# A change to a kernel

A Trainium2 kernel in raw Bass. Each change is traced through the code before it is run; then its result is given, and at the end why.

## The inputs

From the reference program:

~~~python
D_MODEL = 1024
BATCH = 1
SEQ = 1024
DEPTH = 1
CTX_LEN = 256
GRID_W = 64
N_HEADS = 16
N_KV_HEADS = 4
HEAD_DIM = 64
Q_GROUP = N_HEADS // N_KV_HEADS
WINDOW = 128
BLOCK = 128
N_FOURIER_GROUPS = 4
FOURIER_GROUP_DIM = 128
FOURIER_WIDTH = N_FOURIER_GROUPS * FOURIER_GROUP_DIM
D_FF = 2816
ROPE_BASE = 10000.0
AXIS_ROT_DIM = HEAD_DIM // 2
N_MOD = 9
RMS_EPS = 1e-6
NEG_INF = -1e30
ATTN_Q_W = N_HEADS * HEAD_DIM
ATTN_KV_W = N_KV_HEADS * HEAD_DIM
Q_OFF = 0
K_OFF = Q_OFF + ATTN_Q_W
V_OFF = K_OFF + ATTN_KV_W
U_OFF = V_OFF + ATTN_KV_W
GA_OFF = U_OFF + FOURIER_WIDTH
GF_OFF = GA_OFF + D_MODEL
D_IN = GF_OFF + D_MODEL
kernel_name = "hybrid_dit_window_gqa_fnet_macaron"
_drawn_inputs = setup_inputs
def setup_inputs(seed: int = 0) -> dict:
    key = jax.random.key(seed)
    ks = jax.random.split(key, 24)
    f32 = jnp.float32
    def dense(k, shape, fan_in, gain=1.0):
        return jax.random.normal(k, shape, f32) * (gain * fan_in ** -0.5)
    def gain_vec(k, shape):
        return 1.0 + 0.05 * jax.random.normal(k, shape, f32)
    return {
        "x": jax.random.normal(ks[0], (BATCH, SEQ, D_MODEL), f32),
        "c": jax.random.normal(ks[1], (BATCH, D_MODEL), f32),
        "ctx": jax.random.normal(ks[2], (BATCH, CTX_LEN, D_MODEL), f32),
        "c_ctx": jax.random.normal(ks[3], (D_MODEL,), f32),
        "w_ada": dense(ks[4], (DEPTH, D_MODEL, N_MOD * D_MODEL), D_MODEL, 0.5),
        "b_ada": 0.02 * jax.random.normal(ks[5], (DEPTH, N_MOD * D_MODEL), f32),
        "g_ffn1": gain_vec(ks[6], (DEPTH, D_MODEL)),
        "w_ffn1_in": dense(ks[7], (DEPTH, D_MODEL, 2 * D_FF), D_MODEL),
        "w_ffn1_out": dense(ks[8], (DEPTH, D_FF, D_MODEL), D_FF),
        "g_mix": gain_vec(ks[9], (DEPTH, D_MODEL)),
        "w_in": dense(ks[10], (DEPTH, D_MODEL, D_IN), D_MODEL),
        "attn_sink": 0.5 * jax.random.normal(ks[11], (DEPTH, N_HEADS), f32),
        "w_attn_branch": dense(ks[12], (DEPTH, ATTN_Q_W, D_MODEL), ATTN_Q_W),
        "w_fourier_branch": dense(ks[13], (DEPTH, FOURIER_WIDTH, D_MODEL), FOURIER_WIDTH),
        "w_out": dense(ks[14], (DEPTH, D_MODEL, D_MODEL), D_MODEL),
        "g_ffn2": gain_vec(ks[15], (DEPTH, D_MODEL)),
        "w_ffn2_in": dense(ks[16], (DEPTH, D_MODEL, 2 * D_FF), D_MODEL),
        "w_ffn2_out": dense(ks[17], (DEPTH, D_FF, D_MODEL), D_FF),
        "g_final": gain_vec(ks[18], (D_MODEL,)),
    }
def setup_inputs(seed=0):
    import zlib
    import numpy as np
    out = dict(_drawn_inputs(seed))
    spreads = {}
    factors = {'ctx': 4.984,
     'b_ada': 3.753,
     'g_ffn1': 7.214,
     'g_mix': 8.0,
     'attn_sink': 8.0,
     'g_ffn2': 7.734}
    for name, (base, spread) in spreads.items():
        noise = np.random.default_rng([zlib.crc32(name.encode()), seed]).standard_normal(out[name].shape)
        drawn = base * np.exp(spread * noise) if base else spread * noise
        out[name] = __import__('jax').numpy.asarray(drawn.astype(out[name].dtype))
    for name, factor in factors.items():
        out[name] = (out[name] * factor).astype(out[name].dtype)
    return out
~~~

## The kernel

This version passes the check below. Parts that the changes do not touch are left out, as marked.

~~~python
from contextlib import ExitStack
import concourse.bass as bass
from concourse import mybir
ACT = mybir.ActivationFunctionType
ALU = mybir.AluOpType
AX = mybir.AxisListType
F32 = mybir.dt.float32
R32 = mybir.dt.float32r
P = 128
D = 1024
KD = D // P
SEQ, CTX = 1024, 256
NT = 512
# ... lines 14 to 17 left out
NB = SEQ // P
NKT = (SEQ + CTX) // P
NG = 4
# ... lines 21 to 28 left out
PAN_KV = PAN_FOU + NG + NB
# ... lines 30 to 33 left out
PAN_END = PAN_FFN2 + 6 * NPAIR
FIL_FFN1 = 1
FIL_FOU = FIL_FFN1 + 36 * NPAIR
FIL_KV = FIL_FOU + (2 + NB) * NG + NB - 1 + NG
FIL_ATT = FIL_KV + 18
# ... lines 39 to 45 stand in the diff
def build(nc, T):
    with ExitStack() as ctx:
        base = 16512
        def at(name, off, shape, dt=F32):
            return nc.alloc_sbuf_tensor_at(name, shape, dt, offset=base + off)
        def sem(name):
            return ctx.enter_context(nc.semaphore(name))
        HH, HL = 0, 32768
        RING = 65536
        CON = RING + 6 * 4096
        POOL = CON + 6272
# ... lines 57 to 59 left out
        whi = [at(f"whi{s}", RING + (2 + s) * 4096, [P, D], R32) for s in range(2)]
        wlo = [at(f"wlo{s}", RING + (4 + s) * 4096, [P, D], R32) for s in range(2)]
# ... lines 62 to 65 left out
        gateT = at("gateT", c, [P, 3, KD, 2]); c += 192
# ... lines 67 to 69 left out
        ones = at("ones", c, [P, P]); c += 512
        ident = at("ident", c, [P, P]); c += 512
        identR = at("identR", c, [P, P], R32); c += 512
        mask_f = at("mask_f", c, [P, 2, P]); c += 1024
        maskR = at("maskR", c, [P, 2, P], R32); c += 1024
        altR = at("altR", c, [P, 2], R32); c += 32
        alt_f = at("alt_f", c, [P, 2]); c += 32
        sink_f = at("sink_f", c, [P, 16, 2]); c += 128
        sink_r = at("sink_r", c, [P, 16]); c += 64
        sinkH = at("sinkH", c, [P, 16, 2], R32); c += 128
        sinkL = at("sinkL", c, [P, 16, 2], R32); c += 128
        rows = at("rows", c, [NROW, P]); c += 512
        assert c <= POOL, c - POOL
        x_lat = at("x_lat", POOL, [P, KD, SEQ])
        x_ctx = at("x_ctx", POOL + 32768, [P, KD, CTX])
        Ch = at("Ch", POOL + 40960, [P, KD, CTX], R32)
        Cl = at("Cl", POOL + 49152, [P, KD, CTX], R32)
        NRM = POOL + 57344
        sq = [at(f"sq{s}", NRM + 2048 * s, [P, NT]) for s in range(2)]
# ... lines 89 to 94 stand in the diff
        rstd = [at(f"rstd{b}", GB + 32768 + 2048 * b, [P, NT]) for b in range(3)]
        x_in = at("x_in", HH, [P, NKT, D])
        ada = [at(f"ada{s}", GB + 4096 * s, [P, D]) for s in range(8)]
        adaH = whi + [at(f"adaH{s}", HL + 8192 + 4096 * s, [P, D], R32) for s in range(2)]
        adaL = wlo + [at(f"adaL{s}", HL + 16384 + 4096 * s, [P, D], R32) for s in range(2)]
        mod_row = at("mod_row", NRM, [4, D])
        condS = at("condS", NRM + 12288, [P, KD, 4], R32)
        pick = at("pick", NRM + 12544, [4, 2])
        xcH = at("xcH", POOL, [P, NG, NB, 2 * P], R32)
        xcL = at("xcL", GB + 8192, [P, NG, NB, 2 * P], R32)
        chan_f = at("chan_f", POOL + 32768, [P, 2 * P])
        chanH = at("chanH", POOL + 33792, [P, 2 * P], R32)
        chanL = at("chanL", POOL + 34816, [P, 2 * P], R32)
# ... lines 108 to 115 stand in the diff
        sinT = at("sinT", ROPE + 4096, [P, SEQ])
        swp = [at(f"swp{s}", ROPE + 8192 + 2048 * s, [P, NT]) for s in range(2)]
        rot = [at(f"rot{s}", ROPE + 12288 + 2048 * s, [P, NT]) for s in range(2)]
        kH = [at(f"kH{s}", POOL + 2048 * s, [P, NT], R32) for s in range(2)]
        kL = [at(f"kL{s}", POOL + 4096 + 2048 * s, [P, NT], R32) for s in range(2)]
        vT = [at(f"vT{s}", POOL + 8192 + 5120 * s, [P, NKT, P]) for s in range(2)]
        vS = [at(f"vS{s}", POOL + 18432 + 10240 * s, [P, 2, NKT, 2, HEAD], R32) for s in range(2)]
        o = POOL
        keyH = at("keyH", o, [P, SEQ + CTX], R32); o += 5120
        keyL = at("keyL", o, [P, SEQ + CTX], R32); o += 5120
# ... lines 126 to 154 left out
        mergedH = [Yh[:, k, :] for k in range(YK)] + [at(f"YhE{k}", POOL + 32768 + 8192 * k, [P, SEQ], R32)[:, :] for k in range(2)]
        mergedL = [Yl[:, k, :] for k in range(YK)] + [at(f"YlE{k}", POOL + 36864 + 8192 * k, [P, SEQ], R32)[:, :] for k in range(2)]
        oT = at("oT", HH, [P, KD, SEQ])
        orow = [at(f"orow{s}", HL + 4096 * s, [P, D]) for s in range(2)]
        ps = ctx.enter_context(nc.psum_tensor("ps", [P, 8, NT], F32))
        x_scr = nc.dram_tensor("x_scr", [P, KD, SEQ], F32).ap()
        f_scr = nc.dram_tensor("f_scr", [NG, 2, P, SEQ], R32).ap()
# ... lines 162 to 164 left out
        rows_in = sem("rows_in"); const_in = sem("const_in")
        x_tile_in = [sem(f"x_tile_in{t}") for t in range(NKT)]
        ones_set = sem("ones_set"); consts_set = sem("consts_set")
        cols_set = sem("cols_set"); cond_set = sem("cond_set")
        x_turned = sem("x_turned"); x_even = sem("x_even"); x_odd = sem("x_odd")
        ada_in = [sem(f"ada_in{s}") for s in range(8)]
        ada_used = sem("ada_used"); mod_set = sem("mod_set"); ada_hi = sem("ada_hi"); ada_lo = sem("ada_lo"); row_out = sem("row_out"); mod_turned = sem("mod_turned"); ident_in = sem("ident_in"); gain_set = sem("gain_set")
        panel_in = [sem(f"panel_in{s}") for s in range(2)]
        panel_hi = sem("panel_hi"); panel_split = sem("panel_split"); psum_filled = sem("psum_filled")
        def norm_sems(j):
            return {n: sem(f"n{j}_{n}") for n in ("sq", "ss", "rms", "rstd", "t", "hi", "lo")}
        def ffn_sems(j):
            return {n: sem(f"f{j}_{n}") for n in ("silu", "prod", "ghi", "glo", "acc")}
        N1, N2, N3, N4 = (norm_sems(j) for j in range(1, 5))
# ... lines 179 to 185 stand in the diff
        key_in = sem("key_in"); val_in = sem("val_in"); q_hi = sem("q_hi"); q_lo = sem("q_lo")
        qk_done = sem("qk_done"); max_set = sem("max_set"); exp_set = sem("exp_set"); rsum_set = sem("rsum_set")
        prob_set = sem("prob_set"); pt_turned = sem("pt_turned"); pt_hi = sem("pt_hi"); pt_lo = sem("pt_lo")
        pv_done = sem("pv_done"); o_low = sem("o_low"); o_out = sem("o_out")
        a_hi = sem("a_hi"); a_lo = sem("a_lo")
        fou_in = sem("fou_in"); att_in = sem("att_in"); att_in_late = sem("att_in_late"); sgf = sem("sgf"); yf = sem("yf"); sga = sem("sga"); ya = sem("ya"); ysum = sem("ysum")
        y_hi = sem("y_hi"); y_lo = sem("y_lo"); x_back = sem("x_back")
        x_res = sem("x_res")
        o_turned = sem("o_turned"); o_even = sem("o_even"); o_odd = sem("o_odd"); stored = [sem(f"stored{s}") for s in range(2)]
        CREDIT = [(panel_split, 2), (F1["silu"], 3), (F1["prod"], 3), (F1["glo"], 3), (F1["acc"], 4),
                  (F2["silu"], 2), (F2["prod"], 2), (F2["glo"], 2), (F2["acc"], 4),
# ... lines 197 to 210 left out
        def _(sp):
            sp.dma_start(rows[ROW_B:ROW_C, :], T["b_ada"].rearrange("(r n) -> r n", n=P)).then_inc(rows_in, 16)
            for r, name in ((ROW_C, "c"), (ROW_CCTX, "c_ctx"), (ROW_G1, "g_ffn1"), (ROW_GM, "g_mix"),
                            (ROW_G2, "g_ffn2"), (ROW_GF, "g_final")):
                sp.dma_start(rows[r:r + KD, :], T[name].rearrange("(r n) -> r n", n=P)).then_inc(rows_in, 16)
            sp.dma_start(ident[:, :], T["ident"]).then_inc(ident_in, 16)
            for t in range(NKT):
                src = T["x"][t * P:(t + 1) * P, :] if t < NB else T["ctx"][(t - NB) * P:(t - NB + 1) * P, :]
                sp.dma_start(x_in[:, t, :], src).then_inc(x_tile_in[t], 16)
            def ada_load(m, k):
                sp.dma_start(ada[k][:, :], T["w_ada"][k * P:(k + 1) * P, bass.ds(m, D)]).then_inc(ada_in[k], 16)
# ... lines 222 to 235 left out
            def ffn_load(j, p0):
                win, wout = chunks(w_in[j]), chunks(w_out[j])
                with sp.Fori(0, NPAIR) as i:
# ... lines 239 to 243 left out
                    for half in range(2):
                        load(half, i * 6 + (p0 + 4 + half + 1), raw[half][:, :].rearrange("p (f n) -> p f n", f=2),
                             lambda at, half=half: wout[:, bass.ds(at, 2), half * NT:(half + 1) * NT], i * 2)
            ffn_load(1, PAN_FFN1)
            win = chunks(T["w_in"])
            for g in range(NG):
                load(g % 2, PAN_FOU + g + 1, k3(raw[g % 2]), lambda at, g=g: win[:, :, U_OFF + g * P:U_OFF + (g + 1) * P], 0)
            for n in range(NB):
                load(n % 2, PAN_FOU + NG + n + 1, raw[n % 2][:, :], lambda at, n=n: T["dft_pos"][n * P:(n + 1) * P, :], 0)
# ... lines 253 to 256 left out
            def key_load(g):
                for z, part in enumerate((keyH, keyL)):
                    for h in range(2):
                        sp.dma_start(part[HEAD * h:HEAD * (h + 1), :].bitcast(F32), k_scr[z, g * HEAD:(g + 1) * HEAD, :].bitcast(F32)).then_inc(key_in, 16)
            def val_load(g):
                sp.dma_start(val[:, :, :].rearrange("p t n -> p (t n)").bitcast(F32), v_scr[:, g, :].bitcast(F32)).then_inc(val_in, 16)
            att_load(0)
            att_load(1)
            for s in range(2):
                sp.wait_ge(k_saved[s], 32 * 3)
            sp.wait_ge(v_saved, 32)
            sp.wait_ge(v_lo, 6)
            key_load(0)
            val_load(0)
            att_load(2)
            att_load(3)
            wf, wa, wo = chunks(T["w_fourier_branch"]), chunks(T["w_attn_branch"]), chunks(T["w_out"])
            def fou_gate_load(d, z=0):
# ... lines 275 to 281 stand in the diff
                    att_load(j + 4)
                if j == 2 * NKV - 2:
                    fou_gate_load(0)
                if j == 2 * NKV - 1:
                    fou_load(0)
                    sp.wait_ge(q_lo, 8 * NKV)
                    sp.dma_start(fouL[:, :, :].bitcast(F32), f_scr[:, 1, :, :].rearrange("g p n -> p g n").bitcast(F32)).then_inc(fou_in, 16)
                if j % 2 and j + 1 < 2 * NKV:
                    sp.wait_ge(qk_done, 2 * NB * (j + 1))
                    key_load(j // 2 + 1)
                    sp.wait_ge(pv_done, 1 + NB * (j + 1))
                    val_load(j // 2 + 1)
                sp.wait_ge(a_lo, 2 * j + 2)
                for z, part in enumerate((aH, aL)):
                    sp.dma_start(a_scr[j, z, :, :].bitcast(F32), part[:, :].bitcast(F32)).then_inc(a_saved, 16)
            with sp.Fori(0, KD - 1) as d:
                fou_gate_load(d, 1)
                fou_load(d, 1)
            with sp.Fori(0, KD // 2) as i:
                for n in range(2):
                    load(n, i * 2 + (PAN_MRG + 2 * KD + n + 1), k3(raw[n]), lambda at: win[:, :, bass.ds(at, P)], i * (2 * P) + (GA_OFF + n * P))
            with sp.Fori(0, KD // 2) as i:
                for n in range(2):
                    load(n, i * 2 + (PAN_MRG + 3 * KD + n + 1), k3(raw[n]), lambda at: wa[:, :, bass.ds(at, P)], i * (2 * P) + n * P)
            with sp.Fori(0, KD // 2) as i:
# ... lines 307 to 309 left out
            for t in range(NB):
                sp.wait_ge(o_even, t + 1)
                sp.wait_ge(o_odd, t + 1)
                sp.dma_start(T["out"][t * P:(t + 1) * P, :], orow[t % 2][:, :]).then_inc(stored[t % 2], 16)
            for s in range(2):
                sp.wait_ge(stored[s], 16 * NB // 2)
        @block.tensor
        def _(pe):
            pe.wait_ge(rows_in, 7 * 16)
            pe.wait_ge(ident_in, 16)
            pe.transpose(ps[:, 6, 0:NROW], rows[:, :], ident[0:NROW, 0:NROW]).then_inc(psum_filled, 1)
            for t in range(NKT):
                pe.wait_ge(x_tile_in[t], 16)
                for half in range(2):
                    if t >= 2:
                        pe.wait_ge(x_odd if half else x_even, t - 1)
                    for k in range(4):
                        kk = half * 4 + k
                        mm = pe.transpose(ps[:, 2 * (t % 2) + half, k * P:(k + 1) * P], x_in[:, t, kk * P:(kk + 1) * P], ident[:, :])
                    mm.then_inc(x_turned, 1)
# ... lines 330 to 337 left out
            def three(out, lh, ll, rh, rl, start, stop):
                pe.matmul(out, lh, rh, start=start, stop=False)
                pe.matmul(out, lh, rl, start=False, stop=False)
                return pe.matmul(out, ll, rh, start=False, stop=stop)
            def project(bank, s, hi, lo, t0, n, nk=KD, waits={}):
                for k in range(nk):
                    rh, rl = (t[k][:, t0:t0 + n] if isinstance(t, list) else t[:, k, t0:t0 + n] for t in (hi, lo))
                    if k in waits:
                        pe.wait_ge(*waits[k])
                    mm = three(ps[:, bank, 0:n], whi[s][:, k * P:(k + 1) * P], wlo[s][:, k * P:(k + 1) * P],
                               rh, rl, k == 0, k == nk - 1)
                mm.then_inc(psum_filled, 1)
            def ffn_mm(S, blocks, p0, NS):
                nb = len(blocks)
                with pe.Fori(0, NPAIR) as i:
                    for fl in range(2):
                        for half in range(2):
                            s = 2 * fl + half
                            pe.wait_ge(panel_split, i * 6 + (2 + p0 + s + 1))
                            for b, (_, hi, lo, t0, n, _, _) in enumerate(blocks):
                                pe.wait_ge(NS["lo"], KD * (b + 1))
                                pe.wait_ge(S["prod" if half else "silu"], i * (2 * nb) + (fl * nb + b + 1))
                                if half and fl == 0:
                                    pe.wait_ge(S["acc"], i * (8 * nb) + 4)
                                project(3 * half + b, s % 2, hi, lo, t0, n)
                    for half in range(2):
                        pe.wait_ge(panel_split, i * 6 + (2 + p0 + 4 + half + 1))
                        for b, (_, _, _, _, n, _, g0) in enumerate(blocks):
# ... lines 366 to 375 stand in the diff
            pe.wait_ge(cols_set, 1)
            norm_mm(N1, ALL)
            pe.wait_ge(cond_set, 4)
            pe.wait_ge(N1["rms"], 3)
            def ada_mm(m, k):
# ... lines 381 to 383 left out
                for half in range(2):
                    w = slice(half * NT, (half + 1) * NT)
                    pe.matmul(ps[0:4, 4 + half, :], condS[:, k, :], adaH[k % 4][:, w], start=(k == 0), stop=False)
                    mm = pe.matmul(ps[0:4, 4 + half, :], condS[:, k, :], adaL[k % 4][:, w], start=False, stop=(k == KD - 1))
                mm.then_inc(ada_used, 1)
            def ada_turn(m):
                pe.wait_ge(row_out, m * 2)
                pe.wait_ge(mod_set, m)
                for d in range(KD):
                    mm = pe.matmul(ps[:, 7, 2 * d:2 * d + 2], mod_row[:, d * P:(d + 1) * P], pick[:, :],
                                   start=(d == 0), stop=True, skip_group_check=True)
                mm.then_inc(mod_turned, 1)
# ... lines 396 to 435 left out
            for n in range(NB):
                pe.wait_ge(panel_split, 2 + PAN_FOU + NG + n + 1)
                st, sp_ = n == 0, n == NB - 1
                for g in range(NG):
# ... lines 440 to 446 left out
                    for z in range(2):
                        mm = three(ps[:, 2 * g + z, :], xcH[:, g, n, z * P:(z + 1) * P], xcL[:, g, n, z * P:(z + 1) * P],
                                   whi[n % 2][:, z * NT:(z + 1) * NT], wlo[n % 2][:, z * NT:(z + 1) * NT], st, sp_)
                    if st:
                        mm = alternating()
                    if sp_ or g == NG - 1:
                        mm.then_inc(psum_filled, 1)
            for n in range(4):
                pe.wait_ge(panel_split, 2 + PAN_KV + n + 1)
                for b, (_, hi, lo, t0, m, _, _) in enumerate(ALL):
                    pe.wait_ge(N2["lo"], KD * (b + 1))
                    bank = 3 * (n % 2) + b
                    if n < 2:
                        pe.wait_ge(f_sum, bank // 2 + 1)
                    else:
                        pe.wait_ge(rot_set, 3 * (n - 2) + b + 1)
                    project(bank, n % 2, hi, lo, t0, m)
            pe.wait_ge(f_sum, NG)
            for e in range(6):
                vc, g0 = e // 3, 4 * (e % 3)
# ... lines 467 to 469 left out
                for t in range(min(4, NKT - g0)):
                    mm = pe.transpose(ps[:, 6 + e % 2, t * P:(t + 1) * P], vT[vc][:, g0 + t, :], ident[:, :])
                mm.then_inc(psum_filled, 1)
            pe.wait_ge(v_lo, 6)
            def q_part(pj, b, bank, k0, k1):
                s = pj % 2
                for k in range(k0, k1):
                    mm = three(ps[:, bank, :], whi[s][:, k * P:(k + 1) * P], wlo[s][:, k * P:(k + 1) * P],
                               Hh[:, k, b * NT:(b + 1) * NT], Hl[:, k, b * NT:(b + 1) * NT], k == 0, k == KD - 1)
                if k1 == KD:
                    mm.then_inc(psum_filled, 1)
            def scores(g, pj, b, h):
                keys = KEYS[b]
                loc = len(keys) - 2
                if h == 0:
                    pe.wait_ge(q_lo, g * 8 + (pj * 4 + (b // 4 + 1) * 2))
                pe.wait_ge(exp_set, g * (4 * NB) + ((pj * NB + b) * 2 + h + 1))
# ... lines 487 to 509 stand in the diff
                    return
                if e == 0:
                    pe.wait_ge(prob_set, g * (4 * NB) + ((pl * NB + b) * 2 + 2))
                tiles = [(t, h) for t in range(len(KEYS[b])) for h in range(2)]
                pe.wait_ge(pt_lo, g * (2 * NGROUP) + (pl * NGROUP + GROUP0[b] + e + 1))
                for z, (t, h) in enumerate(tiles[4 * e:4 * e + 4]):
                    mm = pe.matmul(ps[:, 4 + (GROUP0[b] + e) % 2, z * P:(z + 1) * P], pr[b % 2][h][:, t * P:(t + 1) * P], dg[b % 2][h][:, :],
                                   start=(z == 0), stop=True, skip_group_check=True)
                mm.then_inc(pt_turned, 1)
            def mix(g, pl, b):
                keys = KEYS[b]
# ... lines 521 to 524 left out
                for t, kt in enumerate(keys):
                    pe.matmul(ps[:, 7, 0:2 * P], val[:, kt, :], ptH[b % 2][:, t * 2 * P:(t + 1) * 2 * P], start=(t == 0), stop=False)
                    mm = pe.matmul(ps[:, 7, 0:2 * P], val[:, kt, :], ptL[b % 2][:, t * 2 * P:(t + 1) * 2 * P],
                                   start=False, stop=(t == len(keys) - 1))
                mm.then_inc(pv_done, 1)
            def pair(g, pl, last):
                fill = {0: (0, 0, 3), 1: (0, 3, 6), 2: (0, 6, 8), 4: (1, 0, 2), 5: (1, 2, 4), 6: (1, 4, 6), 7: (1, 6, 8)}
                for b in range(NB):
# ... lines 533 to 547 left out
                    if b in fill and not last:
                        half, k0, k1 = fill[b]
# ... lines 550 to 607 left out
            for t in range(NB):
                pe.wait_ge(N4["t"], KD * (t // 4 + 1))
                for half in range(2):
                    if t >= 2:
                        pe.wait_ge(o_odd if half else o_even, t - 1)
                    for k in range(4):
                        kk = half * 4 + k
                        mm = pe.transpose(ps[:, 2 * (t % 2) + half, k * P:(k + 1) * P], oT[:, kk, t * P:(t + 1) * P], ident[:, :])
                    mm.then_inc(o_turned, 1)
        @block.scalar
        def _(act):
# ... lines 619 to 647 left out
            def ffn_act(S, blocks, p0, f0, last=False):
                nb = len(blocks)
                def body(i, final=False):
                    filled = [0, nb, 2 * nb, 3 * nb, 4 * nb, 8 * nb]
                    for s in range(6):
                        if not (final and s == 5):
                            split_hi((s + 1) % 2, i * 48 + 16 * ((p0 + s + 1) // 2 + 1), i * (12 * nb) + (f0 + filled[s]))
                        fl = s // 2
                        for b, (_, _, _, _, n, _, g0) in enumerate(blocks):
                            if s in (0, 2):
                                act.wait_ge(psum_filled, i * (12 * nb) + (f0 + filled[s] + b + 1))
                                act.wait_ge(S["glo"], i * (2 * nb) + (fl * nb + b + 1))
                                act.activation(act_t[:, g0:g0 + n], ps[:, b, 0:n], ACT.Silu).then_inc(S["silu"], 1)
                            if s in (1, 3):
                                act.wait_ge(S["prod"], i * (2 * nb) + (nb + fl * nb + b + 1))
                                act.activation(gH[:, fl, g0:g0 + n], act_t[:, g0:g0 + n], ACT.Copy).then_inc(S["ghi"], 1)
# ... lines 664 to 670 left out
            def ada_split(m, k):
# ... lines 672 to 674 left out
                act.activation(adaH[k % 4][:, :], ada[k][:, :], ACT.Copy).then_inc(ada_hi, 1)
            def row_copy(m):
                act.wait_ge(ada_used, m * KD)
                act.wait_ge(mod_turned, m)
                act.activation(mod_row[:, 0:NT], ps[0:4, 4, :], ACT.Copy).then_inc(row_out, 1)
            for k in range(KD):
                ada_split(0, k)
# ... lines 682 to 688 stand in the diff
            row_copy(NMOD)
            act.wait_ge(gain_set, 1)
            norm_act(N1, ALL, 0)
            ffn_act(F1, ALL, PAN_FFN1, FIL_FFN1)
            act.wait_ge(F1["acc"], 4 + 24 * NPAIR)
# ... lines 694 to 699 left out
            def u_out(g):
                for b in range(2):
                    act.wait_ge(psum_filled, FIL_FOU + (2 + NB) * max(g - 1, 0) + 2 * (g > 0) + b + 1)
                    act.activation(uH[g % 2][:, b * NT:(b + 1) * NT], ps[:, 2 * (g % 2) + b, :], ACT.Copy).then_inc(u_hi, 1)
            def xc_out(g):
                for n in range(NB):
                    act.wait_ge(psum_filled, FIL_FOU + 4 + (2 + NB) * g - 2 * (g == NG - 1) + n + 1)
                    act.activation(xcH[:, g, n, :], ps[:, 4 + n % 4, 0:2 * P], ACT.Copy).then_inc(xc_hi, 1)
            fou_split(1, 0)
            u_out(0)
            act.wait_ge(chan_in, 16)
            act.activation(chanH[:, :], chan_f[:, :], ACT.Copy).then_inc(chan_hi, 1)
# ... lines 712 to 722 left out
            for n in range(NB - 1):
                fou_split(NG + n + 2, (2 + NB) * NG + n + 1)
            for g in range(NG):
                act.wait_ge(psum_filled, FIL_FOU + (2 + NB) * NG + NB - 1 + g + 1)
                if g > 0:
# ... lines 728 to 736 stand in the diff
                    z = 3 * n + b
                    if n < 2:
                        act.wait_ge(rot_set, z + 1)
                        if z >= 2:
                            act.wait_ge(k_saved[z % 2], 32 * (z // 2))
                        act.activation(kH[z % 2][:, 0:m], rot[z % 2][:, 0:m], ACT.Copy).then_inc(k_hi, 1)
                    else:
                        act.wait_ge(psum_filled, FIL_KV + z + 1)
                        act.activation(vT[n - 2][:, g0 // P:(g0 + m) // P, :], ps[:, 3 * (n % 2) + b, 0:m].rearrange("p (t n) -> p t n", n=P),
                                       ACT.Copy).then_inc(v_out, 1)
            for e in range(6):
                vc, g0 = e // 3, 4 * (e % 3)
                w = min(4, NKT - g0)
                act.wait_ge(psum_filled, FIL_KV + 12 + e + 1)
                act.activation(vS[vc][:, :, g0:g0 + w, 0, :], ps[:, 6 + e % 2, 0:w * P].rearrange("p (t v e) -> p v t e", v=2, e=HEAD),
                               ACT.Copy).then_inc(v_hi, 1)
# ... lines 753 to 755 left out
            def queries(g, pj, b):
                act.wait_ge(rot_set, g * 4 + (6 + 2 * pj + b + 1))
                for h in range(2):
                    r = slice(HEAD * h, HEAD * (h + 1))
                    act.activation(qS[pj % 2][h][r, b * NT:(b + 1) * NT], rot[b][r, :], ACT.Copy, scale=HEAD ** -0.5).then_inc(q_hi, 1)
# ... lines 761 to 766 left out
            def turned_hi(g, pl, b, e):
# ... lines 768 to 771 left out
                act.activation(ptH[b % 2][:, NT * e:NT * e + w], ps[:, 4 + (GROUP0[b] + e) % 2, 0:w], ACT.Copy).then_inc(pt_hi, 1)
            def low_out(g, pl, b):
                act.wait_ge(pv_done, g * (2 * NB) + (1 + pl * NB + b + 1))
                act.activation(oLow[b % 2][:, :, :], ps[HEAD:P, 7, 0:2 * P].rearrange("p (h n) -> p h n", h=2), ACT.Copy).then_inc(o_low, 1)
# ... lines 776 to 858 left out
        def _(dve):
            dve.memset(ones[:, :], 1.0).then_inc(ones_set, 1)
            dve.memset(epsT[:, :], EPS)
            dve.wait_ge(psum_filled, 1)
            dve.tensor_copy(cols[:, :], ps[:, 6, 0:NROW]).then_inc(cols_set, 1)
# ... lines 864 to 867 left out
            def split_lo(s, n):
                dve.wait_ge(panel_hi, n)
                dve.tensor_tensor(wlo[s][:, :], raw[s][:, :], whi[s][:, :].bitcast(F32), ALU.subtract).then_inc(panel_split, 1)
# ... lines 871 to 874 left out
            def norm_dve(S, blocks, j, last=False):
                for b, (x, hi, lo, t0, n, c, _) in enumerate(blocks):
                    dve.wait_ge(S["rstd"], b + 1)
                    def low(k):
                        dve.wait_ge(S["hi"], b * KD + k + 1)
                        dve.scalar_tensor_tensor(lo[:, k, t0:t0 + n], tn[k % 2][:, 0:n], modT[:, 3 * j, k, c:c + 1],
                                                 hi[:, k, t0:t0 + n].bitcast(F32), ALU.add, ALU.subtract).then_inc(S["lo"], 1)
                    for k in range(KD):
                        gain = cols[:, ROW_GF + k:ROW_GF + k + 1] if last else gainT[:, j, k, c:c + 1]
                        dst = oT[:, k, t0:t0 + n] if last else tn[k % 2][:, 0:n]
                        if not last and b * KD + k >= 2:
                            dve.wait_ge(S["lo"], b * KD + k - 1)
                        dve.scalar_tensor_tensor(dst, x[:, k, t0:t0 + n], gain, rstd[b][:, 0:n], ALU.mult, ALU.mult).then_inc(S["t"], 1)
# ... lines 888 to 891 left out
            def ffn_dve(S, blocks, p0, f0, j, last=False):
                nb = len(blocks)
                def body(i, final=False):
                    filled = [0, nb, 2 * nb, 3 * nb, 4 * nb, 8 * nb]
                    for s in range(6):
                        if not (final and s == 5):
# ... lines 898 to 917 stand in the diff
                if last:
                    body(NPAIR - 1, True)
            dve.wait_ge(cond_set, 3)
            dve.tensor_tensor(condS[:, :, 2:4], cond[:, :, :], condS[:, :, 0:2].bitcast(F32), ALU.subtract)
            dve.wait_ge(ident_in, 16)
            dve.tensor_tensor(pick[:, :], ident[0:4, 0:2], ident[0:4, 2:4], ALU.add).then_inc(cond_set, 1)
            norm_dve_rstd(N1, ALL)
            def ada_split(m, k):
                dve.wait_ge(ada_hi, m * KD + (k + 1))
                dve.tensor_tensor(adaL[k % 4][:, :], ada[k][:, :], adaH[k % 4][:, :].bitcast(F32), ALU.subtract).then_inc(ada_lo, 1)
# ... lines 928 to 931 left out
            def mod_add(m):
                dve.wait_ge(mod_turned, m + 1)
                dve.tensor_tensor(modT[:, bass.ds(m - 1, 1), :, :], ps[:, 7, 0:2 * KD].rearrange("p (a d s) -> p a d s", a=1, s=2),
                                  cols[:, bass.ds((m - 1) * KD, KD)].unsqueeze(1).unsqueeze(3).to_broadcast([P, 1, KD, 2]), ALU.add).then_inc(mod_set, 1)
            for k in range(KD):
                ada_split(0, k)
# ... lines 938 to 944 stand in the diff
            split_lo(0, 1)
            row_copy(NMOD)
            mod_add(NMOD)
            dve.wait_ge(mod_set, NMOD + 1)
            for j, r in enumerate((ROW_G1, ROW_GM, ROW_G2)):
                for s in range(2):
                    dve.scalar_tensor_tensor(gainT[:, j, :, s], modT[:, 3 * j + 1, :, s], 1.0, cols[:, r:r + KD], ALU.add, ALU.mult)
                last = dve.tensor_scalar(gateT[:, j, :, :], modT[:, 3 * j + 2, :, :], 1.0 if j == 1 else 0.5, None, ALU.mult)
# ... lines 953 to 958 left out
            dve.tensor_copy(identR[:, :], ident[:, :])
            dve.tensor_copy(maskR[:, :, :], mask_f[:, :, :])
            dve.tensor_copy(altR[:, :], alt_f[:, :]).then_inc(consts_set, 1)
            dve.memset(sink_f[:, :, 1:2], NEG)
            dve.tensor_copy(sink_f[:, :, 0], sink_r[:, :]).then_inc(cols_set, 1)
            dve.wait_ge(cols_set, 2)
# ... lines 965 to 970 stand in the diff
            norm_dve(N2, ALL, 1)
            dve.wait_ge(x_saved, 16)
            def u_low(g):
                for b in range(2):
                    dve.wait_ge(u_hi, g * 2 + b + 1)
                    w = slice(b * NT, (b + 1) * NT)
                    dve.tensor_tensor(uL[g % 2][:, w], ps[:, 2 * (g % 2) + b, :], uH[g % 2][:, w].bitcast(F32), ALU.subtract).then_inc(u_lo, 1)
            def xc_low(g):
                for n in range(NB):
                    dve.wait_ge(xc_hi, g * NB + n + 1)
                    dve.tensor_tensor(xcL[:, g, n, :], ps[:, 4 + n % 4, 0:2 * P], xcH[:, g, n, :].bitcast(F32), ALU.subtract).then_inc(xc_lo, 1)
# ... lines 982 to 985 left out
            dve.wait_ge(chan_hi, 1)
            dve.tensor_tensor(chanL[:, :], chan_f[:, :], chanH[:, :].bitcast(F32), ALU.subtract).then_inc(chan_lo, 1)
# ... lines 988 to 998 left out
            for n in range(NB - 1):
                fou_split(NG + n + 2)
            for g in range(NG):
                dve.wait_ge(fb_out, g + 1)
                if g > 0:
                    dve.wait_ge(f_lo, g)
                dve.tensor_tensor(fT[:, 1:NT], ps[:, 2 * g, 1:NT], fB[:, 1:NT], ALU.subtract)
                dve.tensor_tensor(fT[:, SEQ - 1:NT:-1], ps[:, 2 * g, 1:NT], fB[:, 1:NT], ALU.add)
# ... lines 1007 to 1013 stand in the diff
                    dve.stream_shuffle(swp[z % 2][:, 0:n], ps[:, s, 0:n], [i ^ 1 for i in range(32)]).then_inc(swapped, 1)
                    return by_cos
                return dve.tensor_copy(rot[z % 2][:, 0:n], ps[:, s, 0:n])
            dve.wait_ge(rope_in, 32)
            for n in range(4):
# ... lines 1019 to 1021 left out
                for b, (_, _, _, t0, m, _, _) in enumerate(ALL):
                    z = 3 * n + b
                    dve.wait_ge(psum_filled, FIL_KV + z + 1)
                    if z >= 2:
                        dve.wait_ge(k_lo, z - 1)
                    if b < 2:
                        rotate(3 * n + b, z, t0, m, True)
                        dve.wait_ge(cos_mul, 2 * n + b + 1)
                        dve.wait_ge(sin_mul, 2 * n + b + 1)
                        dve.tensor_tensor(rot[z % 2][:, 0:m], rot[z % 2][:, 0:m], swp[z % 2][:, 0:m], ALU.add).then_inc(rot_set, 1)
                    else:
                        rotate(3 * n + b, z, t0, m, False).then_inc(rot_set, 1)
                    dve.wait_ge(k_hi, z + 1)
                    dve.tensor_tensor(kL[z % 2][:, 0:m], rot[z % 2][:, 0:m], kH[z % 2][:, 0:m].bitcast(F32), ALU.subtract).then_inc(k_lo, 1)
            for e in range(6):
                vc, g0 = e // 3, 4 * (e % 3)
                w = min(4, NKT - g0)
                dve.wait_ge(v_hi, e + 1)
                dve.tensor_tensor(vS[vc][:, :, g0:g0 + w, 1, :], ps[:, 6 + e % 2, 0:w * P].rearrange("p (t v e) -> p v t e", v=2, e=HEAD),
                                  vS[vc][:, :, g0:g0 + w, 0, :].bitcast(F32), ALU.subtract).then_inc(v_lo, 1)
# ... lines 1042 to 1044 left out
            def q_rotate(g, pj, b, bank):
                dve.wait_ge(psum_filled, g * 4 + (FIL_ATT + 2 * pj + b + 1))
                rotate(bank, b, b * NT, NT, True)
            def q_add(g, pj, b):
                dve.wait_ge(cos_mul, g * 4 + (4 + 2 * pj + b + 1))
                dve.wait_ge(sin_mul, g * 4 + (4 + 2 * pj + b + 1))
                dve.tensor_tensor(rot[b][:, :], rot[b][:, :], swp[b][:, :], ALU.add).then_inc(rot_set, 1)
# ... lines 1052 to 1169 left out
            with dve.Fori(0, KD // 2) as i:
                for n in range(2):
                    split_lo((n + 1) % 2, i * 2 + (PAN_OUT + n + 2))
                    for b in range(2):
                        dve.wait_ge(psum_filled, i * 4 + (FIL_OUT + 2 * n + b + 1))
# ... lines 1175 to 1177 left out
                        dve.scalar_tensor_tensor(xd, ps[:, 4 + 2 * n + b, :], gt, xd, ALU.mult, ALU.add).then_inc(x_res, 1)
# ... lines 1179 to 1191 left out
        def _(pool):
            for z, (s, n) in enumerate(CREDIT):
                pool.memset(dummy[:, z:z + 1], 0.0).then_inc(s, n)
            def freed(saved, free, i, col):
                pool.wait_ge(saved, i * 32 + 32)
                pool.wait_ge(free, i + 1)
                pool.tensor_tensor(dummy[:, col:col + 1], dummy[:, 0:1], dummy[:, 0:1], ALU.add).then_inc(free, 1)
            pool.wait_ge(F1["acc"], 4 + 24 * NPAIR)
            pool.dma_start(x_scr, x_lat[:, :, :]).then_inc(x_saved, 16)
            pool.dma_start(cosT[:, :], T["rope_cos"]).then_inc(rope_in, 16)
            pool.dma_start(sinT[:, :], T["rope_sin"]).then_inc(rope_in, 16)
            pool.wait_ge(N2["lo"], 3 * KD)
            pool.dma_start(chan_f[:, :], T["dft_chan"]).then_inc(chan_in, 16)
# ... lines 1205 to 1211 stand in the diff
            for n in range(2):
                for b, (_, _, _, t0, m, _, g0) in enumerate(ALL):
                    z = 3 * n + b
                    if b < 2:
                        pool.wait_ge(swapped, 2 * n + b + 1)
                        sine(z, m, t0)
                    pool.wait_ge(k_lo, z + 1)
                    for q, part in enumerate((kH, kL)):
                        pool.dma_start(k_scr[q, n * P:(n + 1) * P, g0:g0 + m], part[z % 2][:, 0:m]).then_inc(k_saved[z % 2], 16)
# ... lines 1221 to 1230 left out
            def diagonal(g, pj, b, h):
                pool.wait_ge(rsum_set, g * (4 * NB) + ((pj * NB + b) * 2 + h + 1))
                z = slice(2 * (b % 2) + h, 2 * (b % 2) + h + 1)
                pool.tensor_tensor(dg[b % 2][h][:, :], ident[:, :], rsum[:, z].to_broadcast([P, P]), ALU.mult).then_inc(prob_set, 1)
# ... lines 1235 to 1313 left out
~~~

## The check

Each version is built for the chip and then run in the instruction-level simulator with its race detector on. The run must end, and the outputs must be finite and agree with the reference within bounds. A version can fail by a data race, a semaphore race, a deadlock, NaN or inf, wrong values, a read of memory that it has not written, or a refusal by the build. The simulator fills memory that was never written with NaN and refuses most reads of bytes that still belong to an earlier tile. The race detector takes semaphore waits and drains, with what follows from them, as order. Queue order serves between TensorE's matmuls and transposes, except in the row-tile case below; on another engine it does not order a compute instruction's write after an earlier compute instruction's read, whatever the distance. It also counts as data races, when nothing orders them, two engines on one PSUM bank and 32-partition quadrant, reads included; two matmuls from different row tiles of one tiling mode into one bank and quadrant; and two Pool instructions in which different Q7 cores both read or both write the same 16 partitions, the cores being counted from each operand's start partition. A wait on an engine's compute instruction covers its earlier compute instructions. Most reads of SBUF or PSUM bytes last written under another tensor's name are refused, padding included.

## Change 1, to the kernel above

~~~diff
--- before.py
+++ after.py
@@ -39,7 +39,7 @@
 FIL_MRG = FIL_ATT + 4 * NKV
 FIL_OUT = FIL_MRG + 8 * KD
 FIL_FFN2 = FIL_OUT + 2 * KD
-KEYS = [[k for k in (b - 1, b, b + 1) if 0 <= k < NB] + [NB, NB + 1] for b in range(NB)]
+KEYS = [[b - 1, b + 1, NB, NB + 1, b] if 0 < b < NB - 1 else sorted([b, 1 if b == 0 else b - 1]) + [NB, NB + 1] for b in range(NB)]
 GROUPS = [-(-2 * len(k) // 4) for k in KEYS]
 GROUP0 = [sum(GROUPS[:b]) for b in range(NB)]
 NGROUP = sum(GROUPS)
@@ -89,6 +89,8 @@
         tn = [at(f"tn{s}", NRM + 4096 + 2048 * s, [P, NT]) for s in range(2)]
         rms = [at(f"rms{s}", NRM + 8192 + 2048 * s, [P, NT]) for s in range(2)]
         GB = NRM + 16384
+        sinkR = at("sinkR", GB + 40960, [P, 16, 2], R32)
+        onesR = at("onesR", GB + 40960 + 128, [P, P], R32)
         gH = at("gH", GB, [P, 2, SEQ + CTX], R32)
         gL = at("gL", GB + 10240, [P, 2, SEQ + CTX], R32)
         act_t = at("act_t", GB + 20480, [P, SEQ + CTX])
@@ -108,8 +110,8 @@
         uH = [at(f"uH{s}", NRM + 8192 * s, [P, SEQ], R32) for s in range(2)]
         uL = [at(f"uL{s}", NRM + 8192 * s + 4096, [P, SEQ], R32) for s in range(2)]
         fT = at("fT", NRM, [P, SEQ])
-        fH = at("fH", NRM + 4096, [P, SEQ], R32)
-        fL = at("fL", NRM + 8192, [P, SEQ], R32)
+        fH = [at(f"fH{s}", (NRM + 4096, POOL + 32768)[s], [P, SEQ], R32) for s in range(2)]
+        fL = [at(f"fL{s}", (NRM + 8192, POOL + 36864)[s], [P, SEQ], R32) for s in range(2)]
         fB = at("fB", NRM + 12288, [P, NT])
         ROPE = GB
         cosT = at("cosT", ROPE, [P, SEQ])
@@ -179,7 +181,7 @@
         F1, F2 = ffn_sems(1), ffn_sems(2)
         x_saved = sem("x_saved")
         u_hi = sem("u_hi"); u_lo = sem("u_lo"); xc_hi = sem("xc_hi"); xc_lo = sem("xc_lo")
-        fb_out = sem("fb_out"); f_sum = sem("f_sum"); f_hi = sem("f_hi"); f_lo = sem("f_lo"); f_saved = sem("f_saved"); chan_in = sem("chan_in"); chan_hi = sem("chan_hi"); chan_lo = sem("chan_lo")
+        fb_out = sem("fb_out"); f_sum = sem("f_sum"); f_hi = sem("f_hi"); f_lo = sem("f_lo"); f_saved = [sem(f"f_saved{s}") for s in range(2)]; chan_in = sem("chan_in"); chan_hi = sem("chan_hi"); chan_lo = sem("chan_lo")
         rope_in = sem("rope_in"); swapped = sem("swapped"); sin_mul = sem("sin_mul"); rot_set = sem("rot_set")
         k_hi = sem("k_hi"); k_lo = sem("k_lo"); k_saved = [sem(f"k_saved{s}") for s in range(2)]
         v_out = sem("v_out"); v_hi = sem("v_hi"); v_lo = sem("v_lo"); v_saved = sem("v_saved"); cos_mul = sem("cos_mul"); a_saved = sem("a_saved")
@@ -275,7 +277,8 @@
                 load(0, d * 2 + (PAN_MRG + 2 * z + 1), k3(raw[0]), lambda at: win[:, :, bass.ds(at, P)], d * P + (z * P + GF_OFF))
             def fou_load(d, z=0):
                 load(1, d * 2 + (PAN_MRG + 2 * z + 2), raw[1][:, 0:NG * P].rearrange("p (k n) -> p k n", k=NG), lambda at: wf[:, :, bass.ds(at, P)], d * P + z * P)
-            sp.wait_ge(f_saved, 32 * NG)
+            for s in range(2):
+                sp.wait_ge(f_saved[s], 32 * NG // 2)
             sp.dma_start(fouH[:, :, :].bitcast(F32), f_scr[:, 0, :, :].rearrange("g p n -> p g n").bitcast(F32)).then_inc(fou_in, 16)
             for j in range(2 * NKV):
                 if j + 4 < 2 * NKV:
@@ -366,10 +369,12 @@
                             if half == 0:
                                 pe.wait_ge(S["glo"], i * (2 * nb) + (nb + nb + b + 1))
                             for d in range(4):
+                                if half == 0 and b == 0 and d >= 2 and d - 1 < nb:
+                                    pe.wait_ge(S["prod"], i * (2 * nb) + (nb + nb + d - 1 + 1))
                                 pe.wait_ge(S["acc"], i * (8 * nb) + ((half * nb + b) * 4 + d + 1))
                                 for fl in range(2):
                                     w = slice(fl * NT + d * P, fl * NT + (d + 1) * P)
-                                    mm = three(ps[:, 4 + d, 0:n], whi[half][:, w], wlo[half][:, w],
+                                    mm = three(ps[:, 4 + (d + 2) % 4, 0:n], whi[half][:, w], wlo[half][:, w],
                                                gH[:, fl, g0:g0 + n], gL[:, fl, g0:g0 + n], fl == 0, fl == 1)
                                 mm.then_inc(psum_filled, 1)
             pe.wait_ge(ones_set, 1)
@@ -487,23 +492,27 @@
                 S = ps[:, 2 * h:2 * h + 2, :].rearrange("p a n -> p (a n)")
                 q = qS[pj % 2][h][:, b * P:(b + 1) * P]
                 k0 = keys[0] * P
-                runs = [(0, k0, loc * P)]
-                if loc == 3:
-                    runs += [(384, SEQ, P), (512, SEQ + P, P)]
+                inner = len(keys) == 5
+                def near(part):
+                    if inner:
+                        return part[:, k0:k0 + 4 * P].rearrange("p (a n) -> p a n", a=2)[:, :, 0:P]
+                    return part[:, k0:k0 + 2 * P]
+                runs = [(0, near), (2 * P, lambda part: part[:, SEQ:SEQ + 2 * P])]
+                if inner:
+                    runs += [(4 * P, lambda part: part[:, b * P:(b + 1) * P])]
+                for r0, of in runs:
+                    w = P if r0 == 4 * P else 2 * P
+                    pe.matmul(S[:, r0:r0 + w], q, of(keyH), start=(r0 % NT == 0), stop=False, skip_group_check=True)
+                    pe.matmul(S[:, r0:r0 + w], q, of(keyL), start=False, stop=True, skip_group_check=True)
+                if inner:
+                    pe.matmul(S[:, 0:2 * P], identR[:, :], maskR[:, :, :], start=False, stop=True, skip_group_check=True)
+                elif b == 0:
+                    pe.matmul(S[:, P:2 * P], identR[:, :], maskR[:, 1, :], start=False, stop=True, skip_group_check=True)
                 else:
-                    runs += [(256, SEQ, 2 * P)]
-                for r0, c0, w in runs:
-                    pe.matmul(S[:, r0:r0 + w], q, keyH[:, c0:c0 + w], start=(r0 % NT == 0), stop=False, skip_group_check=True)
-                    pe.matmul(S[:, r0:r0 + w], q, keyL[:, c0:c0 + w], start=False, stop=True, skip_group_check=True)
-                if b > 0:
                     pe.matmul(S[:, 0:P], identR[:, :], maskR[:, 0, :], start=False, stop=True, skip_group_check=True)
-                if b < NB - 1:
-                    r0 = (loc - 1) * P
-                    pe.matmul(S[:, r0:r0 + P], identR[:, :], maskR[:, 1, :], start=False, stop=True, skip_group_check=True)
                 r0 = len(keys) * P
                 hd = bass.ds(g * 4 + (2 * pj + h), 1)
-                pe.matmul(S[:, r0:r0 + 2], identR[:, :], sinkH[:, hd, :], start=(r0 % NT == 0), stop=False, skip_group_check=True)
-                pe.matmul(S[:, r0:r0 + 2], identR[:, :], sinkL[:, hd, :], start=False, stop=True,
+                pe.matmul(S[:, r0:r0 + 2], onesR[:, :], sinkR[:, hd, :], start=(r0 % NT == 0), stop=True,
                           skip_group_check=True).then_inc(qk_done, 1)
             def turn(g, pl, b, e):
                 if e >= GROUPS[b]:
@@ -682,7 +691,7 @@
             with act.Fori(1, NMOD) as m:
                 for k in range(KD):
                     ada_split(m, k)
-                    if k == 3:
+                    if k == 2:
                         row_copy(m)
             act.wait_ge(ada_used, NMOD * KD - 3)
             split_hi(0, 16, 1)
@@ -728,9 +737,9 @@
                     act.wait_ge(f_sum, g)
                 act.activation(fB[:, :], ps[:, 2 * g + 1, :], ACT.Copy).then_inc(fb_out, 1)
                 act.wait_ge(f_sum, g + 1)
-                if g > 0:
-                    act.wait_ge(f_saved, 32 * g)
-                act.activation(fH[:, :], fT[:, :], ACT.Copy).then_inc(f_hi, 1)
+                if g > 1:
+                    act.wait_ge(f_saved[g % 2], 32 * (g // 2))
+                act.activation(fH[g % 2][:, :], fT[:, :], ACT.Copy).then_inc(f_hi, 1)
             for n in range(4):
                 split_hi((n + 1) % 2, 16 * ((PAN_KV + n + 1) // 2 + 1), FIL_KV + 3 * n)
                 for b, (_, _, _, _, m, _, g0) in enumerate(ALL):
@@ -898,20 +907,23 @@
                             split_lo((s + 1) % 2, i * 6 + (p0 + s + 2))
                         fl = s // 2
                         if s in (1, 3):
-                            for b, (_, _, _, _, n, _, g0) in enumerate(blocks):
-                                dve.wait_ge(psum_filled, i * (12 * nb) + (f0 + filled[s] + b + 1))
-                                dve.wait_ge(S["silu"], i * (2 * nb) + (nb + fl * nb + b + 1))
-                                dve.tensor_tensor(act_t[:, g0:g0 + n], ps[:, 3 + b, 0:n], act_t[:, g0:g0 + n], ALU.mult).then_inc(S["prod"], 1)
-                            for b, (_, _, _, _, n, _, g0) in enumerate(blocks):
-                                dve.wait_ge(S["ghi"], i * (2 * nb) + (fl * nb + b + 1))
-                                dve.tensor_tensor(gL[:, fl, g0:g0 + n], act_t[:, g0:g0 + n], gH[:, fl, g0:g0 + n].bitcast(F32),
-                                                  ALU.subtract).then_inc(S["glo"], 1)
+                            for b in range(nb + 1):
+                                if b < nb:
+                                    n, g0 = blocks[b][4], blocks[b][6]
+                                    dve.wait_ge(psum_filled, i * (12 * nb) + (f0 + filled[s] + b + 1))
+                                    dve.wait_ge(S["silu"], i * (2 * nb) + (nb + fl * nb + b + 1))
+                                    dve.tensor_tensor(act_t[:, g0:g0 + n], ps[:, 3 + b, 0:n], act_t[:, g0:g0 + n], ALU.mult).then_inc(S["prod"], 1)
+                                if b > 0:
+                                    n, g0 = blocks[b - 1][4], blocks[b - 1][6]
+                                    dve.wait_ge(S["ghi"], i * (2 * nb) + (fl * nb + b))
+                                    dve.tensor_tensor(gL[:, fl, g0:g0 + n], act_t[:, g0:g0 + n], gH[:, fl, g0:g0 + n].bitcast(F32),
+                                                      ALU.subtract).then_inc(S["glo"], 1)
                         if s >= 4:
                             for b, (x, _, _, t0, n, c, _) in enumerate(blocks):
                                 for d in range(4):
                                     k = (s - 4) * 4 + d
                                     dve.wait_ge(psum_filled, i * (12 * nb) + (f0 + filled[s] + 4 * b + d + 1))
-                                    dve.scalar_tensor_tensor(x[:, k, t0:t0 + n], ps[:, 4 + d, 0:n], gateT[:, j, k, c:c + 1],
+                                    dve.scalar_tensor_tensor(x[:, k, t0:t0 + n], ps[:, 4 + (d + 2) % 4, 0:n], gateT[:, j, k, c:c + 1],
                                                              x[:, k, t0:t0 + n], ALU.mult, ALU.add).then_inc(S["acc"], 1)
                 with dve.Fori(0, NPAIR - last) as i:
                     body(i)
@@ -938,7 +950,7 @@
             with dve.Fori(1, NMOD) as m:
                 for k in range(KD):
                     ada_split(m, k)
-                    if k == 3:
+                    if k == 2:
                         row_copy(m)
                     if k == 6:
                         mod_add(m)
@@ -965,6 +977,11 @@
             dve.tensor_copy(sinkH[:, :, :], sink_f[:, :, :]).then_inc(cols_set, 1)
             dve.wait_ge(cols_set, 3)
             dve.tensor_tensor(sinkL[:, :, :], sink_f[:, :, :], sinkH[:, :, :].bitcast(F32), ALU.subtract).then_inc(cols_set, 1)
+            dve.tensor_copy(onesR[:, :], ones[:, :])
+            dve.wait_ge(cols_set, 4)
+            dve.tensor_scalar(sink_f[:, :, :], sinkH[:, :, :].bitcast(F32), ident[:, 0:1], None, ALU.mult).then_inc(cols_set, 1)
+            dve.wait_ge(cols_set, 5)
+            dve.scalar_tensor_tensor(sinkR[:, :, :], sinkL[:, :, :].bitcast(F32), ident[:, 1:2], sink_f[:, :, :], ALU.mult, ALU.add).then_inc(cols_set, 1)
             ffn_dve(F1, ALL, PAN_FFN1, FIL_FFN1, 0)
             dve.wait_ge(F1["acc"], 4 + 24 * NPAIR)
             norm_dve_rstd(N2, ALL)
@@ -1007,7 +1024,7 @@
                 dve.tensor_copy(fT[:, NT:NT + 1], fB[:, 0:1])
                 dve.tensor_copy(fT[:, 0:1], ps[:, 2 * g, 0:1]).then_inc(f_sum, 1)
                 dve.wait_ge(f_hi, g + 1)
-                dve.tensor_tensor(fL[:, :], fT[:, :], fH[:, :].bitcast(F32), ALU.subtract).then_inc(f_lo, 1)
+                dve.tensor_tensor(fL[g % 2][:, :], fT[:, :], fH[g % 2][:, :].bitcast(F32), ALU.subtract).then_inc(f_lo, 1)
             def rotate(s, z, t0, n, lat):
                 if lat:
                     by_cos = dve.tensor_tensor(rot[z % 2][:, 0:n], ps[:, s, 0:n], cosT[:, t0:t0 + n], ALU.mult).then_inc(cos_mul, 1)
@@ -1205,7 +1222,7 @@
             for g in range(NG):
                 pool.wait_ge(f_lo, g + 1)
                 for z, part in enumerate((fH, fL)):
-                    pool.dma_start(f_scr[g, z, :, :], part[:, :]).then_inc(f_saved, 16)
+                    pool.dma_start(f_scr[g, z, :, :], part[g % 2][:, :]).then_inc(f_saved[g % 2], 16)
             def sine(z, n, t0):
                 pool.tensor_tensor(swp[z % 2][:, 0:n], swp[z % 2][:, 0:n], sinT[:, t0:t0 + n], ALU.mult).then_inc(sin_mul, 1)
             pool.wait_ge(rope_in, 32)
~~~

### Trace

1. The hunks in order.
- `KEYS`: inner blocks become `[b-1, b+1, 8, 9, b]`, edge blocks keep four tiles.
- `sinkR`, `onesR`: new, at GB+40960 and GB+41088.
- `fH`, `fL`: become pairs; slot 1 at POOL+32768 and POOL+36864. `f_saved` becomes two semaphores.
- SP: waits for 64 on each `f_saved`.
- `ffn_mm`: down-projection banks become `4 + (d + 2) % 4`, with a new `prod` wait. `ffn_dve`: the same banks, and prod and glo interleaved.
- `scores`: new runs, one mask matmul for inner blocks, one sink matmul.
- ACT and DVE: `row_copy` at k == 2.
- ACT, DVE, Pool: the f loop uses slot g % 2. DVE builds `sinkR`, `onesR` with waits on `cols_set` up to 5.

2. `scores`, b = 1: k0 = 0, `near` takes columns 0:512 as two runs of 256 and keeps the first 128 of each: tiles 0 and 2. At b = 6, k0 = 640 and the slice ends at 1152, below 1280; tiles 5 and 7. The context run fills columns 256:512, tile b fills 512:640. Both masks cover 0:256, mask 0 on b-1 and mask 1 on b+1, as before. At b = 0 keys are [0, 1, 8, 9] with mask 1 on 128:256; at b = 7 they are [6, 7, 8, 9] with mask 0 on 0:128. `mix` follows `KEYS`.

3. Do the start flags lose a sum? Run 0 starts the first bank. The context run has start False over cleared bits, so it overwrites and keyL adds, as the Trainium skill's PSUM page states for has_written. Run 512 starts the second bank, and the inner sink at 640 overwrites cleared bits. In edge blocks r0 = 512 and the sink starts the bank itself. No sum is lost.

4. Sink value: `sink_f` becomes sinkH times identity column 0, nonzero only on partition 0; adding sinkL times column 1 fills partition 1. A ones matrix sums partitions, giving H + L on every row, provided `sink_r` carries one value per head on all partitions; its load is left out. NEG times 0 is a finite zero. `wait_ge(cols_set, 4)` orders sinkL's write and its read of `sink_f` before the overwrite; 5 orders the final read. The early `ones` memset is covered by the wait on 3. PE reaches `scores` only after `q_lo`, a later DVE increment, so `onesR` and `sinkR` are written.

5. Space: POOL = 65536 + 24576 + 6272 = 96384; NRM = 153728; GB = 170112. `onesR` ends at 170112 + 41600 = 211712, plus base 16512 = 228224, under 229376. `xcL` spans GB+8192 to GB+40960, ending where `sinkR` starts. Rstd ends at GB+38912. Attention tensors in the left-out lines cannot be checked here.

6. FFN banks, nb = 3: d = 0..3 write banks 6, 7, 4, 5. Gate products read banks 3, 4, 5. DVE order is prod0, prod1, glo0, prod2, glo1, glo2. Can bank 5 be overwritten before prod2, now that glo0 does not cover it? At d = 2 PE waits for prod 6i + 8, at d = 3 for 6i + 9. With 3 credits, fl = 1 products reach 6i + 7, 8, 9, so banks 4 and 5 are free exactly then. With nb = 2 only d = 2 has the wait, since bank 5 holds no product. The next trip's half 1 waits for acc i*8*nb + 4, all earlier accumulations. DVE reads the same permuted bank.

7. Does the interleave deadlock? prod1 needs PE's second project, which needs no new glo; ghi0 needs prod0 alone. ACT's next silu b waits for glo b, so act_t is safe. It runs through.

8. `row_copy` at k == 2: its printed waits are `ada_used` m * 8 and `mod_turned` m, both met by work of the previous m; moving it earlier on both engines adds no dependence on split 3. PE's order in left-out lines remains, and nothing printed contradicts it.

9. f loop, slots. g = 0, 1 write without a wait. g = 2: `f_saved[0]` ≥ 32, the g = 0 saves. g = 3: `f_saved[1]` ≥ 32, the g = 1 saves. fL follows f_hi. The first write of slot 1 covers chan_f, chanH, chanL (POOL+32768 to 35840). Their last readers are PE channel matmuls and the DVE split; f_sum 2 and the psum_filled before it follow both. x_ctx in those bytes already gave way to chan_f. Reuse inside the loop closes.

10. Who next overwrites slot 1? `vS[1]` is at POOL + 18432 + 10240 = POOL+28672, with 2*10*2*64*4 = 10240 bytes, so it ends at POOL+38912. `fH[1]` is POOL+32768 to 36864 and `fL[1]` starts at 36864. They overlap. At e = 3 ACT writes `vS[1][:, :, 0:4, 0, :]`; its v = 1 half begins at POOL+33792, inside `fH[1]`. Before the change, both f buffers lay in NRM, away from `vS`.

11. Is that write ordered after Pool's g = 3 DMA, which reads `fH[1]`? That DMA and the one that reads `fL[1]` raise `f_saved[1]` from 32 to 64. ACT's last wait on it is for 32. ACT's e loop waits `psum_filled` FIL_KV + 16, whose PE chain has f_sum 4 and v_out; these follow DVE and ACT work, not the save. The only wait for 64 is SP's, placed after its `v_lo` ≥ 6 wait, hence after the vS writes. An unseen line cannot wait on the old `f_saved`, because that name is now a list.

12. Could k_saved order it? ACT waits `k_saved[z % 2]` 32 * (z // 2) for DMAs issued later from Pool. The Trainium skill's DMA page says two DMAs through the same queue are not ordered and completion must come from the DMA's own semaphore. So those waits do not cover the g = 3 save. DVE's write of `vS[1]` at index 1 has the same gap against both buffers.

13. Weighing: scores, sink, banks and row copies close on printed lines. The one open place is `vS[1]` written over `fH[1]` and `fL[1]` while the g = 3 save has no wait before it. In time the DMA may well be finished, but a detector that goes by semaphore order should report a race between the DMA read and the ACT write. Values would probably stay right. The forecast is a data race.

Verdict before the run: it fails with a data race (chance of passing: 12 in 100).

### Result

The version passed the check.

## Why change 1 passed

A near version failed with a semaphore race:

~~~text
SemaphoreRace: Activation (I-5985) waits for semaphore $187 f_saved >= 32, which can be met by Pool (I-9364) (incremented it to 16), Pool (I-9365) (incremented it to 32) and also by Pool (I-9367) (incremented it to 48), Pool (I-9368) (incremented it to 64): on hardware the wait may pass after either.
~~~

From that version to this one:

~~~diff
--- before.py
+++ after.py
@@ -182,5 +182,5 @@
         x_saved = sem("x_saved")
         u_hi = sem("u_hi"); u_lo = sem("u_lo"); xc_hi = sem("xc_hi"); xc_lo = sem("xc_lo")
-        fb_out = sem("fb_out"); f_sum = sem("f_sum"); f_hi = sem("f_hi"); f_lo = sem("f_lo"); f_saved = sem("f_saved"); chan_in = sem("chan_in"); chan_hi = sem("chan_hi"); chan_lo = sem("chan_lo")
+        fb_out = sem("fb_out"); f_sum = sem("f_sum"); f_hi = sem("f_hi"); f_lo = sem("f_lo"); f_saved = [sem(f"f_saved{s}") for s in range(2)]; chan_in = sem("chan_in"); chan_hi = sem("chan_hi"); chan_lo = sem("chan_lo")
         rope_in = sem("rope_in"); swapped = sem("swapped"); sin_mul = sem("sin_mul"); rot_set = sem("rot_set")
         k_hi = sem("k_hi"); k_lo = sem("k_lo"); k_saved = [sem(f"k_saved{s}") for s in range(2)]
@@ -278,5 +278,6 @@
             def fou_load(d, z=0):
                 load(1, d * 2 + (PAN_MRG + 2 * z + 2), raw[1][:, 0:NG * P].rearrange("p (k n) -> p k n", k=NG), lambda at: wf[:, :, bass.ds(at, P)], d * P + z * P)
-            sp.wait_ge(f_saved, 32 * NG)
+            for s in range(2):
+                sp.wait_ge(f_saved[s], 32 * NG // 2)
             sp.dma_start(fouH[:, :, :].bitcast(F32), f_scr[:, 0, :, :].rearrange("g p n -> p g n").bitcast(F32)).then_inc(fou_in, 16)
             for j in range(2 * NKV):
@@ -738,5 +739,5 @@
                 act.wait_ge(f_sum, g + 1)
                 if g > 1:
-                    act.wait_ge(f_saved, 32 * (g - 1))
+                    act.wait_ge(f_saved[g % 2], 32 * (g // 2))
                 act.activation(fH[g % 2][:, :], fT[:, :], ACT.Copy).then_inc(f_hi, 1)
             for n in range(4):
@@ -1222,5 +1223,5 @@
                 pool.wait_ge(f_lo, g + 1)
                 for z, part in enumerate((fH, fL)):
-                    pool.dma_start(f_scr[g, z, :, :], part[g % 2][:, :]).then_inc(f_saved, 16)
+                    pool.dma_start(f_scr[g, z, :, :], part[g % 2][:, :]).then_inc(f_saved[g % 2], 16)
             def sine(z, n, t0):
                 pool.tensor_tensor(swp[z % 2][:, 0:n], swp[z % 2][:, 0:n], sinT[:, t0:t0 + n], ALU.mult).then_inc(sin_mul, 1)
~~~

The pass rests on two places. The near run bears out the first; the account of the second is inferred.

First, the save semaphores. In the near version the Activation wait on `f_saved >= 32` at g = 2 could be met by the g = 0 increments (16, 32), while Pool's g = 1 saves (48, 64) could already run: two slots allow that. This version counts each slot alone: `act.wait_ge(f_saved[g % 2], 32 * (g // 2))`. At g = 2 only the g = 0 saves feed `f_saved[0]`; its next saves need `f_lo` 3, which follows `f_hi` 3 and hence this wait. The same holds at g = 3 for `f_saved[1]`. The fault is in the message, and the Trainium skill's DMA page gives a remedy: one semaphore per in-flight slot.

Second, `vS[1]` lies over `fH[1]` and part of `fL[1]`. Pool issues the g = 3 saves before the key saves. Activation waits at z = 2 for `k_saved[0]` 32, before any `vS` write, and DVE follows through `v_hi`. The DMA page says that a later completion on one queue of one DMA engine means earlier descriptors there have finished reading, and these saves only read SBUF. That this wait is the one the detector used is likely; no run isolates it.

On a chip. No chip run of this version is shown, and a pass in the simulator leaves that open.

The trace in hindsight. Step 12 went wrong. It says "those waits do not cover the g = 3 save", citing that DMAs on one queue are not ordered. Within one queue of one DMA engine, the page withholds order from an earlier DMA's writes; it says the earlier reads are finished. The save reads `fH[1]` and writes `f_scr`, so the SBUF hazard concerns a read. The printed `act.wait_ge(k_saved[z % 2], 32 * (z // 2))`, with Pool's f saves ahead of its k saves, showed the order. Step 11 is right that no Activation wait on `f_saved[1]` covers the g = 3 save, but its statement that the chain through `v_out` does not follow the save is false: Activation raises `v_out` only after its `k_saved` waits, which cover the save's reads. Step 13's forecast of a data race rests on the same error.

Step 12 also claims that DVE's index-1 writes meet both buffers from the same gap; they too follow `v_hi`, after Activation's waits. Step 9 gives correct wait values but never asks which increments could meet them, the question on which the near version failed. Steps 2 to 8 and the overlap bytes in step 10 recount correctly.

To carry over. When a DMA source buffer becomes two slots, check that every increment a reuse wait does not count is ordered after that wait or after the increments it counts; when later data covers a slot, look also at waits on later DMAs of the same queue, which, on each DMA engine that both use, cover the earlier DMA's reads.
